# A change to a kernel

A Trainium2 kernel in Tile. Each change is traced through the code before it is run; then its result is given, and at the end why.

## The inputs

From the reference program:

~~~python
D_MODEL = 2048
BATCH = 1
SEQ = 512
DEPTH = 1
POOL_WINDOWS = (2, 4, 8, 16)
POOL_GROUPS = 4
POOL_GROUP_DIM = D_MODEL // 16
POOL_WIDTH = POOL_GROUPS * POOL_GROUP_DIM
GDN_HEAD_DIM = 128
GDN_HEADS = (3 * D_MODEL // 8) // GDN_HEAD_DIM
GDN_WIDTH = GDN_HEADS * GDN_HEAD_DIM
GDN_CONV = 4
GDN_CHUNK = 64
LRU_BLOCK_DIM = 128
LRU_WIDTH = D_MODEL - POOL_WIDTH - GDN_WIDTH
LRU_BLOCKS = LRU_WIDTH // LRU_BLOCK_DIM
LRU_CONV = 4
LRU_C = 8.0
IN_SIZES = (POOL_WIDTH, GDN_WIDTH, GDN_WIDTH, GDN_WIDTH, GDN_WIDTH, GDN_HEADS, GDN_HEADS, LRU_WIDTH, LRU_WIDTH)
IN_COLS = POOL_WIDTH + 4 * GDN_WIDTH + 2 * GDN_HEADS + 2 * LRU_WIDTH
D_FF = 3 * D_MODEL
FFN_CONV = 3
EPS = 1e-6
kernel_name = 'hymba_pool_gdn_rglru_convffn'
_drawn_inputs = setup_inputs
def setup_inputs(seed: int = 0) -> dict:
    key = jax.random.key(seed)
    ks = jax.random.split(key, 24)
    f32 = jnp.float32
    L = DEPTH
    nrm = lambda k, shape, sc: jax.random.normal(k, shape, f32) * sc
    gain = lambda k, shape: 1.0 + 0.02 * jax.random.normal(k, shape, f32)
    dt = jnp.exp(jax.random.uniform(ks[8], (L, GDN_HEADS), f32, np.log(1e-3), np.log(1e-1)))
    a0 = jax.random.uniform(ks[17], (L, LRU_WIDTH), f32, 0.9, 0.999) ** (1.0 / LRU_C)
    return {
        'x': nrm(ks[0], (BATCH, SEQ, D_MODEL), 1.0),
        'norm1_w': gain(ks[1], (L, D_MODEL)),
        'w_in': nrm(ks[2], (L, D_MODEL, IN_COLS), D_MODEL ** -0.5),
        'pool_w': nrm(ks[3], (L, POOL_GROUPS, POOL_GROUP_DIM, POOL_GROUP_DIM), POOL_GROUP_DIM ** -0.5),
        'pool_b': nrm(ks[4], (L, POOL_GROUPS, POOL_GROUP_DIM), 0.01),
        'pool_scale': 0.5 + 0.05 * jax.random.normal(ks[5], (L, POOL_WIDTH), f32),
        'gdn_conv_w': nrm(ks[6], (L, GDN_CONV, 3 * GDN_WIDTH), GDN_CONV ** -0.5),
        'gdn_a_log': jnp.log(jax.random.uniform(ks[7], (L, GDN_HEADS), f32, 1.0, 16.0)),
        'gdn_dt_bias': dt + jnp.log(-jnp.expm1(-dt)),
        'gdn_norm_w': gain(ks[9], (L, GDN_HEAD_DIM)),
        'lru_conv_w': nrm(ks[10], (L, LRU_CONV, LRU_WIDTH), LRU_CONV ** -0.5),
        'lru_conv_b': nrm(ks[11], (L, LRU_WIDTH), 0.01),
        'lru_wa': nrm(ks[12], (L, LRU_BLOCKS, LRU_BLOCK_DIM, LRU_BLOCK_DIM), LRU_BLOCK_DIM ** -0.5),
        'lru_ba': nrm(ks[13], (L, LRU_WIDTH), 0.01),
        'lru_wx': nrm(ks[14], (L, LRU_BLOCKS, LRU_BLOCK_DIM, LRU_BLOCK_DIM), LRU_BLOCK_DIM ** -0.5),
        'lru_bx': nrm(ks[15], (L, LRU_WIDTH), 0.01),
        'lru_lambda': jnp.log(a0 / (1.0 - a0)),
        'w_out': nrm(ks[16], (L, D_MODEL, D_MODEL), D_MODEL ** -0.5),
        'norm2_w': gain(ks[18], (L, D_MODEL)),
        'ffn_up': nrm(ks[19], (L, D_MODEL, 2 * D_FF), D_MODEL ** -0.5),
        'ffn_conv_w': nrm(ks[20], (L, FFN_CONV, D_FF), FFN_CONV ** -0.5),
        'ffn_down': nrm(ks[21], (L, D_FF, D_MODEL), D_FF ** -0.5),
        'final_norm_w': gain(ks[22], (D_MODEL,)),
    }
def setup_inputs(seed=0):
    import zlib
    import numpy as np
    out = dict(_drawn_inputs(seed))
    spreads = {}
    factors = {'norm1_w': 3.662,
     'pool_b': 64.0,
     'gdn_norm_w': 6.837,
     'lru_conv_b': 2.936,
     'lru_ba': 64.0,
     'lru_bx': 64.0,
     'norm2_w': 11.508,
     'final_norm_w': 7.944,
     'pool_scale': 6.437}
    for name, (base, spread) in spreads.items():
        noise = np.random.default_rng([zlib.crc32(name.encode()), seed]).standard_normal(out[name].shape)
        drawn = base * np.exp(spread * noise) if base else spread * noise
        out[name] = __import__('jax').numpy.asarray(drawn.astype(out[name].dtype))
    for name, factor in factors.items():
        out[name] = (out[name] * factor).astype(out[name].dtype)
    return out
~~~

## The kernel

This version passes the check below. Parts that the changes do not touch are left out, as marked.

~~~python
from contextlib import ExitStack
import numpy as np
import concourse.bass as bass
import concourse.tile as tile
from concourse import mybir
F32 = mybir.dt.float32
F32R = mybir.dt.float32r
BF16 = mybir.dt.bfloat16
I32 = mybir.dt.int32
AF = mybir.ActivationFunctionType
ALU = mybir.AluOpType
AX = mybir.AxisListType
PSUM = bass.MemoryType.PSUM
DRAM = bass.MemoryType.DRAM
P = 128
S = 512
D = 2048
KT = D // P
NC = S // P
H = 6
NB = 6
NG = 4
WINS = (2, 4, 8, 16)
NFF = 48
EPS = 1e-6
NT = 11
NW = 4
_W = [("gcw", 72), ("lcw", 24), ("lcb", 6), ("lba", 6), ("lbx", 6), ("lam", 6), ("pb", 4), ("psc", 4),
      ("gnw", 1), ("fcw", 144), ("n2", 16), ("nf", 16)]
COL = {}
_o = 0
for _n, _w in _W:
    COL[_n] = _o
    _o += _w
NPRM = _o
U0, Q0, K0, V0, Z0, A0, XR0, GR0 = 0, 512, 1280, 2048, 2816, 3584, 3596, 4364
COL0 = {"u": U0, "q": Q0, "k": K0, "v": V0, "z": Z0, "xr": XR0, "gr": GR0}
ORDER = []
for _p in (0, 2, 4):
    ORDER += [("k", _p), ("k", _p + 1), ("q", _p), ("q", _p + 1), ("xr", _p), ("gr", _p),
              ("v", _p), ("v", _p + 1), ("xr", _p + 1), ("gr", _p + 1)]
ORDER += [("u", _g) for _g in range(NG)] + [("z", _h) for _h in range(H)]
UNITS = [(_k, _i, COL0[_k] + P * _i) for _k, _i in ORDER]
NU = len(UNITS)
KORDER = [0, 1, 2, 3] + [10 + i for i in range(6)] + [4 + i for i in range(6)]
G = 2
T_R, T_S, T_T, T_L = 0.216, 0.218, 0.109, 0.858
INV_WAIT = 22.0
DOWN_GAP = 1.2
ND = 4
NWARM = 8
MANUAL = {mybir.EngineType.PE, mybir.EngineType.SP}
def bc(ap, n):
    return ap.unsqueeze(2).broadcast_to([ap.shape[0], ap.shape[1], n])
class Body:
    def __init__(self, tc, io):
        self.tc, self.nc, self.io = tc, tc.nc, io
        self.now, self.cos, self.polling = 0.0, [], False
    def spawn(self, gen):
        self.cos.append([self.now, gen])
        self.poll()
    def poll(self):
        if self.polling:
            return
        self.polling = True
        for co in list(self.cos):
            if co[0] <= self.now and co in self.cos:
                try:
                    d = next(co[1])
                    co[0] = self.now + d
                except StopIteration:
                    self.cos.remove(co)
        self.polling = False
    def step(self, dt):
        self.now += dt
        self.poll()
    def ensure(self, cond):
        while not cond():
            self.now = max(self.now, min(c[0] for c in self.cos))
            self.poll()
    def mm_s(self, out, lhsT, rhs):
        self.nc.tensor.matmul(out, lhsT, rhs, start=True, stop=True)
        self.now += T_S
    def tr_s(self, out, in_):
        self.nc.tensor.transpose(out, in_, self.ident)
        self.now += T_T
    def rsqrt(self, out, a, tag, n, iters=3):
        nc = self.nc
        y = self.sm.tile([P, n], F32, tag=f"rs_y{n}", name=f"{tag}_y", bufs=3)
        t = self.sm.tile([P, n], F32, tag=f"rs_t{n}", name=f"{tag}_t", bufs=3)
        nc.vector.tensor_scalar(t.bitcast(I32), a.bitcast(I32), 1, None, op0=ALU.logical_shift_right)
        nc.vector.tensor_scalar(y.bitcast(I32), t.bitcast(I32), -1, 0x5F3759DF, op0=ALU.mult, op1=ALU.add)
        for i in range(iters):
            nc.vector.scalar_tensor_tensor(out=t, in0=y, scalar=-0.5, in1=y, op0=ALU.mult, op1=ALU.mult)
            nc.vector.tensor_tensor(out=t, in0=t, in1=a, op=ALU.mult)
            nc.vector.scalar_tensor_tensor(out=out if i == iters - 1 else y, in0=t, scalar=1.5, in1=y,
                                           op0=ALU.add, op1=ALU.mult)
    def softplus(self, pool, out, x, n, tag, sign=1.0):
        nc = self.nc
        ab = pool.tile([P, n], F32, tag=f"{tag}a", name=f"{tag}_abs")
        u = pool.tile([P, n], F32, tag=f"{tag}u", name=f"{tag}_u")
        s = pool.tile([P, n], F32, tag=f"{tag}s", name=f"{tag}_s")
        z = pool.tile([P, n], F32, tag=f"{tag}z", name=f"{tag}_z")
        nc.vector.tensor_scalar(ab, x, -1.0, None, op0=ALU.mult)
        nc.vector.tensor_tensor(out=u, in0=ab, in1=x, op=ALU.min)
        nc.scalar.activation(u, u, AF.Exp)
        nc.vector.tensor_scalar(s, u, 2.0, None, op0=ALU.add)
        nc.vector.reciprocal(s, s)
# ... lines 109 to 117 left out
    def token_rstd(self, ssum, pool, tag, out):
        nc = self.nc
        n = ssum.shape[1] // P
        pt = self.aux.tile([P, S], F32, tag="aux", name=f"ps_{tag}")
# ... lines 122 to 124 left out
        ms = pool.tile([P, n], F32, tag=f"ms{n}", name=f"ms_{tag}")
        nc.vector.tensor_scalar(ms, pt[:, 0:n], 1.0 / D, EPS, op0=ALU.mult, op1=ALU.add)
        rt = pool.tile([P, n], F32, tag=f"rt{n}", name=f"rt_{tag}")
        self.rsqrt(rt, ms, tag, n)
        yield 3.5
        ps = self.aux.tile([P, S], F32, tag="aux", name=f"{tag}_ps")
# ... lines 131 to 134 left out
    def prep(self, src, name, pre="w"):
        nc = self.nc
        raw = self.wp.tile([P, 1024], F32, tag="raw", name=f"raw_{name}", bufs=3)
        nc.sync.dma_start(out=raw, in_=src)
        pool, n = (self.wp, NW) if pre == "w" else (self.wd, ND)
        hi = pool.tile([P, 1024], F32R, tag=pre + "hi", name=f"hi_{name}", bufs=n)
        lo = pool.tile([P, 1024], F32R, tag=pre + "lo", name=f"lo_{name}", bufs=n)
        nc.scalar.copy(out=hi, in_=raw)
        nc.vector.tensor_tensor(out=lo, in0=raw, in1=hi.bitcast(F32), op=ALU.subtract)
        return hi, lo
    def prep_half(self, src, i, name):
        return self.prep(src[:, 8 * i:8 * i + 8, :].rearrange("p k c -> p (k c)"), f"{name}_{i}")
    def prep_unit(self, src, name):
        return [self.prep_half(src, i, name) for i in range(2)]
    def mm3(self, ps, hi, lo, sl, a, b, start, stop):
        nc = self.nc
        nc.tensor.matmul(ps, hi[:, sl], a, start=start, stop=False)
        nc.tensor.matmul(ps, hi[:, sl], b, start=False, stop=False)
        nc.tensor.matmul(ps, lo[:, sl], a, start=False, stop=stop)
    def gemm(self, units, ah, al, before=None):
        for kt in range(KT):
            if before is not None:
                before(kt)
            sl = slice((kt % 8) * P, (kt % 8) * P + P)
            for ps, wts in units:
                hi, lo = wts[kt // 8]
                self.mm3(ps, hi, lo, sl, ah[kt], al[kt], kt == 0, kt == KT - 1)
                self.step(3 * T_R)
    def prm(self, name, i=0):
        return self.prmt[:, COL[name] + i:COL[name] + i + 1]
    def square_into(self, ssum, x, pool, d, tag, bufs, eng):
        nc = self.nc
        if d == 0:
            nc.scalar.activation(ssum, x, AF.Square)
            return
        sq = pool.tile([P, ssum.shape[1]], F32, tag=tag, name=f"sq{d}", bufs=bufs)
        nc.scalar.activation(sq, x, AF.Square)
        eng.tensor_tensor(out=ssum, in0=ssum, in1=sq, op=ALU.add)
    def split(self, x, n, name, scale=None):
        nc = self.nc
        h = self.ap_.tile([P, S], F32R, tag=f"ah{n}", name=f"{name}h{n}")
        l = self.ap_.tile([P, S], F32R, tag=f"al{n}", name=f"{name}l{n}")
        if scale is None:
            nc.scalar.copy(out=h, in_=x)
            nc.vector.tensor_tensor(out=l, in0=x, in1=h.bitcast(F32), op=ALU.subtract)
        else:
            nc.scalar.activation(h, x, AF.Copy, scale=scale)
            nc.vector.scalar_tensor_tensor(out=l, in0=x, scalar=scale, in1=h.bitcast(F32),
                                           op0=ALU.mult, op1=ALU.subtract)
        return h, l
    def run(self):
        tc, nc, io = self.tc, self.nc, self.io
        with ExitStack() as ctx:
            pool = lambda name, **k: ctx.enter_context(tc.tile_pool(name=name, **k))
# ... lines 189 to 196 left out
            self.prmt = cp.tile([P, NPRM], F32, name="prmt")
            cst = cp.tile([P, 4, P], F32, name="cst")
# ... lines 199 to 202 left out
    def psum(self, name):
        return self.mm.tile([P, S], F32, tag="mm", name=name)
    def auxt(self, name):
        return self.aux.tile([P, NC, P], F32, tag="aux", name=name)
    def tmp(self, name, shape=None):
        return self.tp.tile(shape or [P, S], F32, tag="t", name=name, bufs=NT)
    def in_phase(self):
        tc, nc, io = self.tc, self.nc, self.io
        with ExitStack() as ctx:
            pool = lambda name, **k: ctx.enter_context(tc.tile_pool(name=name, **k))
# ... lines 213 to 215 left out
            self.tp = pool("tp", bufs=1)
            self.hd = {h: {} for h in range(H)}
            self.pr = {p: {} for p in range(H // 2)}
            self.lh, self.y = {}, {}
# ... lines 220 to 222 left out
            wab = g1.tile([P, KT, 12], F32, name="wab")
            wab2 = [self.gp.tile([P, 8, P], F32R, tag=("LT", "T")[i], name=f"wab2_{i}", bufs=1) for i in range(2)]
            ssum = g1.tile([P, S], F32, name="ssum1")
# ... lines 226 to 229 left out
            n1 = g1.tile([P, KT], F32, name="n1")
            warm = self.tmp("warm")
            nc.vector.memset(warm.bitcast(BF16), 0.0)
            pw = self.auxt("ps_warm").rearrange("p c d -> p (c d)")
            for i in range(NWARM):
                nc.tensor.matmul(pw, warm.bitcast(BF16)[:, 0:P], warm.bitcast(BF16)[:, 0:S], start=True, stop=True)
            def x_tile(kt):
# ... lines 237 to 274 left out
            self.rstd = g1.tile([P, S], F32, name="rstd1b")
            self.rcnt = g1.tile([P, NG, 16], F32, name="rcnt")
# ... lines 277 to 282 left out
            for n in range(2, NU):
                ps = self.psum(f"ps_u{n}")
                self.gemm([(ps, wts.pop(n))], ah, al)
                if n + 2 < NU:
                    wts[n + 2] = self.prep_unit(io["w_in"][n + 2], f"in{n + 2}")
                else:
                    out_w[n + 2 - NU] = [self.prep_half(io["w_out"][n + 2 - NU], 0, f"o{n + 2 - NU}")]
                self.start(n, ps)
                if n == NU - 3:
                    for b in range(NB):
                        self.ensure(lambda: 10 + b in self.y)
                        t = self.gp.tile([P, S], F32, tag=("kbT", "qT")[b % 2], name=f"yr{b}", bufs=3)
                        nc.sync.dma_start(out=t, in_=self.y[10 + b])
# ... lines 296 to 299 left out
            def take(kt):
                for n in range(len(self.ah), min(KT, kt + 3)):
                    k = KORDER[n]
                    if n > kt and k not in self.y:
                        break
                    self.ensure(lambda: k in self.y)
                    h, l = self.split(self.y[k], n, "y")
                    self.ah.append(h)
                    self.al.append(l)
# ... lines 309 to 312 left out
    def start(self, n, ps):
        kind, i, _ = UNITS[n]
        if kind in ("k", "q", "v"):
            self.spawn(self.gdn_front(kind, i, ps))
            if kind == "k" and i % 2 == 1:
                self.spawn(self.gdn_pair(i // 2))
            if kind == "v":
                self.spawn(self.gdn_scan(i))
        elif kind == "xr":
            self.spawn(self.lru_front(i, ps))
        elif kind == "gr":
            self.spawn(self.lru_gate(i, ps))
        elif kind == "z":
            self.spawn(self.z_gate(i, ps))
        else:
            self.spawn(self.pool_mixer(i, ps))
    def evac(self, ps, name):
        x1 = self.tmp(f"x1_{name}")
        self.nc.vector.tensor_tensor(out=x1, in0=ps, in1=self.rstd, op=ALU.mult)
        return x1
    def conv(self, x1, out, wname, i, K, bias=None):
        nc = self.nc
        w = lambda k: self.prm(wname, i * K + k)
        if bias is None:
            nc.scalar.activation(out, x1, AF.Copy, scale=w(K - 1))
        else:
            nc.scalar.activation(out, x1, AF.Identity, bias=bias, scale=w(K - 1))
        for d in range(1, K):
            nc.vector.scalar_tensor_tensor(out=out[:, d:], in0=x1[:, :S - d], scalar=w(K - 1 - d), in1=out[:, d:],
                                           op0=ALU.mult, op1=ALU.add)
    def gdn_gates(self, ssum, psab):
        nc, g1, io = self.nc, self.g1, self.io
        n = NC * H
        sel = g1.tile([P, 12], F32, name="sel")
        nc.sync.dma_start(out=sel, in_=io["sel"])
        hb = g1.tile([P, 2, H], F32, name="hb")
        nc.sync.dma_start(out=hb, in_=io["hb"].broadcast_to([P, 2, H]))
        abT = self.tmp("abT")
        nc.scalar.copy(out=abT, in_=psab)
        yield 1.5
        yield from self.token_rstd(ssum, g1, "n1", self.rstd)
        self.norm_ready = True
        pst = self.aux.tile([P, S], F32, tag="aux", name="ps_ab")
        for c in range(NC):
            nc.tensor.matmul(pst[:, c * 12:(c + 1) * 12], abT[:, c * P:(c + 1) * P], sel, start=True, stop=True)
            self.now += 0.43
        ab = g1.tile([P, NC, 12], F32, name="ab")
        nc.vector.tensor_tensor(out=ab, in0=pst[:, :NC * 12].rearrange("p (c h) -> p c h", c=NC),
                                in1=bc(self.rtok, 12), op=ALU.mult)
        t3 = lambda nm: g1.tile([P, NC, H], F32, name=nm)
        f2 = lambda t: t.rearrange("p c h -> p (c h)")
        beta, g, x, ea = t3("beta"), t3("g"), t3("gx"), g1.tile([P, 1, H], F32, name="ea")
        nc.vector.tensor_tensor(out=x, in0=ab[:, :, 0:H], in1=hb[:, 1:2, :].broadcast_to([P, NC, H]), op=ALU.add)
        nc.scalar.activation(beta, ab[:, :, H:2 * H], AF.Sigmoid)
        nc.scalar.activation(ea, hb[:, 0:1, :], AF.Exp)
        self.softplus(g1, f2(g), f2(x), n, "spg")
        nc.vector.scalar_tensor_tensor(out=g, in0=g, scalar=-1.0, in1=ea.broadcast_to([P, NC, H]),
                                       op0=ALU.mult, op1=ALU.mult)
        yield 17.0
        psg = self.aux.tile([P, S], F32, tag="aux", name="ps_g")
        nc.tensor.matmul(psg[:, 0:n], self.upper, f2(g), start=True, stop=True)
        nc.tensor.matmul(psg[:, n:2 * n], self.ones, f2(g), start=True, stop=True)
        self.now += 0.9
        G = g1.tile([P, 2, NC, H], F32, name="G")
        nc.vector.tensor_copy(G.rearrange("p a c h -> p (a c h)"), psg[:, 0:2 * n])
        eG = g1.tile([P, 2, NC, H], F32, name="eG")
        nc.scalar.activation(eG.rearrange("p a c h -> p (a c h)"), G.rearrange("p a c h -> p (a c h)"), AF.Exp)
        eD = t3("eD")
        nc.vector.tensor_tensor(out=eD, in0=G[:, 1], in1=G[:, 0], op=ALU.subtract)
        nc.scalar.activation(f2(eD), f2(eD), AF.Exp)
        neG = t3("neG")
        nc.vector.tensor_scalar(f2(neG), eG[:, 0].rearrange("p c h -> p (c h)"), -1.0, None, op0=ALU.mult)
        self.gg, self.G, self.eGl, self.eG, self.neG, self.eD, self.beta = g, G[:, 0], eG[:, 1], eG[:, 0], neG, eD, beta
        self.gates_ready = True
    def wait(self, cond, d=0.7):
        while not cond():
            yield d
    def gdn_front(self, kind, h, ps):
        nc, gp = self.nc, self.gp
        blk = {"q": 0, "k": 6, "v": 12}[kind] + h
        hd = self.hd[h]
        yield from self.wait(lambda: hasattr(self, "norm_ready"))
        x1 = self.evac(ps, f"{kind}{h}")
        cv = self.tmp(f"cv_{kind}{h}")
        self.conv(x1, cv, "gcw", blk, 4)
        if kind == "v":
            t = self.tmp(f"vT{h}")
        else:
            t = gp.tile([P, S], F32, tag=f"{kind}T", name=f"{kind}T{h}", bufs=3 if kind == "q" else 2)
        nc.scalar.activation(t, cv, AF.Silu)
        yield 9.5
        yield from self.wait(lambda: self.gates_ready)
        tok = self.auxt(f"tok_{kind}{h}")
        for c in range(NC):
            self.tr_s(tok[:, c, :], t[:, c * P:(c + 1) * P])
        if kind == "v":
            bv = gp.tile([P, NC, P], F32, tag="bv", name=f"bv{h}", bufs=2)
            nc.vector.tensor_tensor(out=bv, in0=tok, in1=bc(self.beta[:, :, h], P), op=ALU.mult)
            hd["bv"] = bv
            return
        sq = self.tmp(f"sq_{kind}{h}", [P, NC, P])
        ss = gp.tile([P, NC], F32, tag=f"ss_{kind}", name=f"ss_{kind}{h}", bufs=2)
        for c in range(NC):
            nc.scalar.activation(sq[:, c, :], tok[:, c, :], AF.Square, accum_out=ss[:, c:c + 1])
        nc.vector.tensor_scalar(ss, ss, EPS, None, op0=ALU.add)
        r = gp.tile([P, NC], F32, tag=f"r_{kind}", name=f"r_{kind}{h}", bufs=4)
        self.rsqrt(r, ss, f"r_{kind}{h}", NC)
        if kind == "q":
            nc.vector.tensor_scalar(r, r, float(P) ** -0.5, None, op0=ALU.mult)
            hd["rq"], hd["q"] = r, t
            yield from self.wait(lambda: "ft" in hd)
            pa = self.auxt(f"ps_at{h}")
            for c in range(NC):
                self.mm_s(pa[:, c, :], hd["k"][:, c * P:(c + 1) * P], t[:, c * P:(c + 1) * P])
            at = gp.tile([P, NC, P], F32, tag="at", name=f"at{h}", bufs=2)
            nc.vector.tensor_tensor(out=at, in0=pa, in1=hd["ft"], op=ALU.mult)
            hd["at"] = at
            return
        br = gp.tile([P, NC], F32, tag="br", name=f"br{h}", bufs=2)
        nc.vector.tensor_tensor(out=br, in0=r, in1=self.beta[:, :, h], op=ALU.mult)
        kb = self.tmp(f"kb{h}", [P, NC, P])
        nc.vector.tensor_tensor(out=kb, in0=tok, in1=bc(br, P), op=ALU.mult)
        dr = gp.tile([P, NC], F32, tag="dr", name=f"dr{h}", bufs=2)
        nc.vector.tensor_tensor(out=dr, in0=r, in1=self.eD[:, :, h], op=ALU.mult)
        kd = gp.tile([P, NC - 1, P], F32, tag="kd", name=f"kd{h}", bufs=3)
        nc.vector.tensor_tensor(out=kd, in0=tok[:, 0:NC - 1, :], in1=bc(dr[:, 0:NC - 1], P), op=ALU.mult)
        hd["kd"] = kd
        pg = self.auxt(f"ps_gb{h}")
        for c in range(NC):
            self.mm_s(pg[:, c, :], self.gg[:, c, h:h + 1].broadcast_to([P, P]), self.upper)
        ft = gp.tile([P, NC, P], F32, tag="ft", name=f"ft{h}", bufs=2)
        for c in range(NC):
            nc.vector.scalar_tensor_tensor(out=ft[:, c, :], in0=pg[:, c, :], scalar=self.G[:, c, h:h + 1],
                                           in1=self.mask, op0=ALU.subtract, op1=ALU.min)
        nc.scalar.activation(ft, ft, AF.Exp)
        nc.gpsimd.tensor_tensor(out=ft, in0=ft, in1=bc(r, P), op=ALU.mult)
        yield 9.0
        pk = self.auxt(f"ps_kb{h}")
        for c in range(NC):
            self.tr_s(pk[:, c, :], kb[:, c, :])
        kbT = gp.tile([P, NC, P], F32, tag="kbT", name=f"kbT{h}", bufs=3)
        nc.scalar.copy(out=kbT, in_=pk)
        yield 2.5
        pr = self.pr[h // 2]
        if "LT" not in pr:
            pr["LT"] = gp.tile([P, 2 * NC, P], F32, tag="LT", name=f"LT{h // 2}", bufs=1)
        pk = self.auxt(f"ps_kk{h}")
        for c in range(NC):
            self.mm_s(pk[:, c, :], t[:, c * P:(c + 1) * P], kbT[:, c, :])
        nc.vector.tensor_tensor(out=pr["LT"][:, (h % 2) * NC:(h % 2 + 1) * NC, :], in0=pk, in1=ft, op=ALU.mult)
        hd["k"], hd["kbT"], hd["ft"] = t, kbT, ft
    def gdn_pair(self, p):
        nc, gp = self.nc, self.gp
        hs = (2 * p, 2 * p + 1)
        yield from self.wait(lambda: all("ft" in self.hd[h] for h in hs))
        LT = self.pr[p]["LT"]
        d1 = self.dr.tile([4, 2 * NC, 32, 32], F32, tag="d1", name=f"d1_{p}", bufs=2)
        for b in range(4):
            nc.gpsimd.dma_start(out=d1[b].rearrange("n s c -> s n c"),
                                in_=LT[32 * b:32 * b + 32, :, 32 * b:32 * b + 32])
        ll = gp.tile([32, 32, 32], F32, tag="T", name=f"ll{p}", bufs=1)
        nc.gpsimd.dma_start(out=ll.rearrange("p s c -> p (s c)"), in_=d1.rearrange("b n s c -> (b n) (s c)"))
        tl = gp.tile([32, 32, 32], F32, tag="TT", name=f"tl{p}", bufs=1)
        nc.gpsimd.memset(tl, 0.0)
        nc.gpsimd.memset(tl.rearrange("p s c -> p (s c)")[:, 0:1024:33], 1.0)
        tm = gp.tile([32, 256], F32, tag="tm", name=f"tm{p}", bufs=1)
        for j in range(31):
            m = 31 - j
            t = tm[:, :m * (j + 1)].rearrange("p (a b) -> p a b", a=m)
            nc.gpsimd.tensor_tensor(out=t, in0=bc(ll[:, j, j + 1:32], j + 1),
                                    in1=tl[:, j:j + 1, 0:j + 1].broadcast_to([32, m, j + 1]), op=ALU.mult)
            nc.gpsimd.tensor_tensor(out=tl[:, j + 1:32, 0:j + 1], in0=tl[:, j + 1:32, 0:j + 1], in1=t,
                                    op=ALU.subtract)
            yield 1.0
        d2 = self.dr.tile([4, 2 * NC, 32, 32], F32, tag="d2", name=f"d2_{p}", bufs=2)
        nc.gpsimd.dma_start(out=d2.rearrange("b n s c -> (b n) (s c)"), in_=tl.rearrange("p s c -> p (s c)"))
        T = gp.tile([P, 2 * NC, P], F32, tag="T", name=f"T{p}", bufs=1)
        nc.gpsimd.memset(T, 0.0)
        for b in range(4):
            nc.gpsimd.dma_start(out=T[32 * b:32 * b + 32, :, 32 * b:32 * b + 32],
                                in_=d2[b].rearrange("n s c -> s n c"))
        yield INV_WAIT
        TT = gp.tile([P, 2 * NC, P], F32, tag="TT", name=f"TT{p}", bufs=1)
        self.tc.keep_in_program_order(
            nc.vector.transpose(TT.rearrange("p n c -> p (n c)"), T.rearrange("p n c -> p (n c)")))
        self.pr[p]["TT"] = TT
        for h in hs:
            s = slice((h % 2) * NC, (h % 2 + 1) * NC)
            self.spawn(self.tri_inverse(h, LT[:, s, :], T[:, s, :], TT[:, s, :]))
    def tri_inverse(self, h, LT, T, TT):
        nc = self.nc
        for lev in (32, 64):
            px = self.auxt(f"ps_x{h}_{lev}")
            for c in range(NC):
                self.mm_s(px[:, c, :], LT[:, c, :], T[:, c, :])
            X = self.tmp(f"X{h}_{lev}", [P, NC, P])
            nc.scalar.copy(out=X, in_=px)
            yield 4.0
            py = self.auxt(f"ps_yt{h}_{lev}")
            for c in range(NC):
                self.mm_s(py[:, c, :], X[:, c, :], TT[:, c, :])
            if lev == 32:
                for r in (0, 64):
                    nc.vector.tensor_scalar(TT[r:r + 32, :, r + 32:r + 64], py[r:r + 32, :, r + 32:r + 64],
                                            -1.0, None, op0=ALU.mult)
                    for c in range(NC):
                        nc.vector.transpose(T[r + 32:r + 64, c, r:r + 32], TT[r:r + 32, c, r + 32:r + 64])
            else:
                nc.vector.tensor_scalar(TT[0:64, :, 64:P], py[0:64, :, 64:P], -1.0, None, op0=ALU.mult)
            yield 4.5
        self.hd[h]["TT"] = TT
    def gdn_scan(self, h):
        nc, gp = self.nc, self.gp
        hd = self.hd[h]
        yield from self.wait(lambda: all(k in hd for k in ("TT", "at", "bv")))
        TT, at, kbT, bv, kd, qT = hd["TT"], hd["at"], hd["kbT"], hd["bv"], hd["kd"], hd["q"]
        o = self.tmp(f"o{h}", [P, NC, P])
        mo = gp.tile([P, NC], F32, tag="mo", name=f"mo{h}", bufs=2)
        sq = self.tmp(f"sqo{h}", [P, NC, P])
        st = None
        small = lambda tag, nm: self.tp.tile([P, P], F32, tag=tag, name=nm, bufs=3)
        for c in range(NC):
            if c == 0:
                r = bv[:, 0, :]
            else:
                a = self.auxt(f"ps_s{h}_{c}")
                self.mm_s(a[:, 0, :], kbT[:, c, :], st)
                self.mm_s(a[:, 1, :], qT[:, c * P:(c + 1) * P], st)
                r = small("r", f"r{h}_{c}")
                nc.vector.scalar_tensor_tensor(out=r, in0=a[:, 0, :], scalar=self.neG[:, c, h:h + 1], in1=bv[:, c, :],
                                               op0=ALU.mult, op1=ALU.add)
                o1 = small("o1", f"o1{h}_{c}")
                nc.scalar.activation(o1, a[:, 1, :], AF.Copy, scale=self.eG[:, c, h:h + 1])
                yield 1.6
            b = self.auxt(f"ps_v{h}_{c}")
            self.mm_s(b[:, 0, :], TT[:, c, :], r)
            vn = small("vn", f"vn{h}_{c}")
            nc.scalar.copy(out=vn, in_=b[:, 0, :])
            yield 1.6
            if c < NC - 1:
                d = self.auxt(f"ps_d{h}_{c}")
                self.mm_s(d[:, 0, :], kd[:, c, :], vn)
                st2 = small("st", f"st{h}_{c}")
                if c == 0:
                    nc.vector.tensor_copy(st2, d[:, 0, :])
                else:
                    nc.vector.scalar_tensor_tensor(out=st2, in0=st, scalar=self.eGl[:, c, h:h + 1], in1=d[:, 0, :],
                                                   op0=ALU.mult, op1=ALU.add)
                st = st2
            po = self.auxt(f"ps_o{h}_{c}")
            self.mm_s(po[:, 0, :], at[:, c, :], vn)
            if c == 0:
                nc.vector.tensor_copy(o[:, 0, :], po[:, 0, :])
            else:
                nc.vector.tensor_tensor(out=o[:, c, :], in0=po[:, 0, :], in1=o1, op=ALU.add)
            nc.scalar.activation(sq[:, c, :], o[:, c, :], AF.Square, accum_out=mo[:, c:c + 1])
            yield 1.8
        rq = hd["rq"]
        t = gp.tile([P, NC], F32, tag="mo2", name=f"mo2{h}", bufs=2)
        nc.vector.scalar_tensor_tensor(out=t, in0=rq, scalar=1.0 / P, in1=rq, op0=ALU.mult, op1=ALU.mult)
        nc.vector.tensor_tensor(out=mo, in0=mo, in1=t, op=ALU.mult)
        nc.vector.tensor_scalar(mo, mo, EPS, None, op0=ALU.add)
        fac = gp.tile([P, NC], F32, tag="fac", name=f"fac{h}", bufs=2)
        self.rsqrt(fac, mo, f"ro{h}", NC)
        nc.vector.tensor_tensor(out=fac, in0=fac, in1=rq, op=ALU.mult)
        nc.gpsimd.tensor_tensor(out=o, in0=o, in1=bc(fac, P), op=ALU.mult)
        yield 11.0
        pt = self.auxt(f"ps_ot{h}")
        for c in range(NC):
            self.tr_s(pt[:, c, :], o[:, c, :])
        yt = self.yp.tile([P, S], F32, name=f"y_gdn{h}")
        nc.scalar.activation(yt, pt.rearrange("p c d -> p (c d)"), AF.Copy, scale=self.prm("gnw"))
        hd["o"] = yt
    def z_gate(self, h, ps):
        nc, hd = self.nc, self.hd[h]
        x1 = self.evac(ps, f"z{h}")
        sz = self.tmp(f"sz{h}")
        nc.scalar.activation(sz, x1, AF.Silu)
        yield from self.wait(lambda: "o" in hd)
        nc.vector.tensor_tensor(out=hd["o"], in0=hd["o"], in1=sz, op=ALU.mult)
        self.y[4 + h] = hd["o"]
    def lru_consts(self):
        nc, g1 = self.nc, self.g1
        n = NB
        sp = g1.tile([P, n], F32, name="lsp")
        self.softplus(g1, sp, self.prmt[:, COL["lam"]:COL["lam"] + n], n, "spl", sign=-1.0)
        self.sc, self.nsc = g1.tile([P, n], F32, name="lsc"), g1.tile([P, n], F32, name="lnsc")
        nc.vector.tensor_scalar(self.sc, sp, -8.0, None, op0=ALU.mult)
        nc.vector.tensor_scalar(self.nsc, sp, 8.0, None, op0=ALU.mult)
    def lru_front(self, b, ps):
        nc, io = self.nc, self.io
        wl = self.gp.tile([P, 2, P], F32, tag="wl", name=f"wl{b}", bufs=2)
        nc.sync.dma_start(out=wl, in_=io["w_lru"][:, :, b, :])
        x1 = self.evac(ps, f"xr{b}")
        xc = self.tmp(f"xc{b}")
        self.conv(x1, xc, "lcw", b, 4, bias=self.prm("lcb", b))
        yield 8.0
        gates = []
        for gi, bn in enumerate(("lba", "lbx")):
            pg = self.aux.tile([P, S], F32, tag="aux", name=f"ps_l{b}_{gi}")
            nc.tensor.matmul(pg, wl[:, gi, :], xc, start=True, stop=True)
            self.now += T_L
            t = self.tmp(f"lg{b}_{gi}")
            nc.scalar.activation(t, pg, AF.Sigmoid, bias=self.prm(bn, b))
            gates.append(t)
        r, i = gates
        nc.gpsimd.tensor_tensor(out=i, in0=i, in1=xc, op=ALU.mult)
        a = self.tmp(f"la{b}")
        nc.scalar.activation(a, r, AF.Exp, scale=self.sc[:, b:b + 1])
        nc.scalar.activation(r, r, AF.Tanh, scale=self.nsc[:, b:b + 1])
        a2 = self.tmp(f"la2{b}")
        nc.gpsimd.tensor_tensor(out=a2, in0=a, in1=a, op=ALU.mult)
        nc.vector.scalar_tensor_tensor(out=a2, in0=a2, scalar=1.0, in1=r, op0=ALU.add, op1=ALU.mult)
        nc.scalar.activation(a2, a2, AF.Sqrt)
        nc.vector.memset(a2[:, 0:1], 1.0)
        nc.vector.tensor_tensor(out=i, in0=i, in1=a2, op=ALU.mult)
        hh = self.tmp(f"lh{b}")
        nc.vector.tensor_tensor_scan(out=hh, data0=a, data1=i, initial=0.0, op0=ALU.mult, op1=ALU.add)
        self.lh[b] = hh
    def lru_gate(self, b, ps):
        nc = self.nc
        x1 = self.evac(ps, f"gr{b}")
        nc.scalar.activation(x1, x1, AF.Gelu_apprx_tanh)
        yield from self.wait(lambda: b in self.lh)
        yl = self.tmp(f"yl{b}")
        nc.vector.tensor_tensor(out=yl, in0=self.lh[b], in1=x1, op=ALU.mult)
        y = self.dr.tile([P, S], F32, name=f"y_lru{b}")
        nc.gpsimd.dma_start(out=y, in_=yl)
        self.y[10 + b] = y
    def pool_mixer(self, g, ps):
        nc = self.nc
        win = WINS[g]
        wp = self.gp.tile([P, P], F32, tag="wl", name=f"wp{g}", bufs=2)
        nc.sync.dma_start(out=wp, in_=self.io["w_pool"][:, g, :])
        u = self.evac(ps, f"u{g}")
        s, k = u, 1
        while k < win:
            s2 = self.tmp(f"pl{g}_{k}")
            nc.scalar.copy(out=s2[:, :k], in_=s[:, :k])
            nc.vector.tensor_tensor(out=s2[:, k:], in0=s[:, k:], in1=s[:, :S - k], op=ALU.add)
            s, k = s2, 2 * k
        d = self.tmp(f"pd{g}")
        nc.vector.scalar_tensor_tensor(out=d, in0=s, scalar=1.0 / win, in1=u, op0=ALU.mult, op1=ALU.subtract)
        nc.vector.tensor_tensor(out=d[:, :win], in0=s[:, :win], in1=self.rcnt[:, g, :win], op=ALU.mult)
        nc.vector.tensor_tensor(out=d[:, :win], in0=d[:, :win], in1=u[:, :win], op=ALU.subtract)
        yield 6.0
        pp = self.aux.tile([P, S], F32, tag="aux", name=f"ps_p{g}")
        nc.tensor.matmul(pp, wp, d, start=True, stop=True)
        self.now += T_L
        y = self.gp.tile([P, S], F32, tag=("kT", "ft")[g % 2], name=f"y_pool{g}", bufs=2)
        nc.vector.tensor_scalar(y, pp, self.prm("pb", g), self.prm("psc", g), op0=ALU.add, op1=ALU.mult)
        self.y[g] = y
    def out_phase(self):
        tc, nc, io = self.tc, self.nc, self.io
        with ExitStack() as ctx:
            pool = lambda name, **k: ctx.enter_context(tc.tile_pool(name=name, **k))
# ... lines 669 to 673 left out
            for d in range(KT):
                if d % 2 == 0:
                    t = xp.tile([P, 2, S], F32, name=f"acc{d}")
# ... lines 677 to 679 left out
            ssum = g2.tile([P, S], F32, tag="ssum", name="ssum2")
            rstd = g2.tile([P, S], F32, tag="rstd", name="rstd2")
            ah, al = [], []
            def out_done(d, ps):
                nc.vector.tensor_tensor(out=acc[d], in0=acc[d], in1=ps, op=ALU.add)
                self.square_into(ssum, acc[d], fp, d, "v1", 2, nc.gpsimd)
            def take(kt):
                while len(ah) < min(KT, kt + 3):
                    d = len(ah)
                    h, l = self.split(acc[d], d, "m", self.prm("n2", d))
                    ah.append(h)
                    al.append(l)
            def norm2():
                yield 5.0
                yield from self.token_rstd(ssum, g2, "n2", rstd)
            out_done(0, self.first_out[0])
            out_done(1, self.first_out[1])
            wts = self.out_w
            up = {}
            for d in range(2, KT):
                ps = self.psum(f"ps_o{d}")
                self.gemm([(ps, wts[d])], self.ah, self.al)
                if d + 2 < KT:
                    wts.append(self.prep_unit(io["w_out"][d + 2], f"o{d + 2}"))
                else:
                    up[d + 2 - KT] = self.prep_unit(io["w_up"][0, d + 2 - KT], f"up{d + 2 - KT}")
                out_done(d, ps)
            gh, gl = {}, {}
            def up_weights(n):
                if n < 2 * NFF:
                    up[n] = self.prep_unit(io["w_up"][n // 2, n % 2], f"up{n}")
            def down_weights(j0, i):
                return [self.prep(io["w_down"][j][:, 1024 * i:1024 * i + 1024], f"d{j}_{i}", "d")
                        for j in range(j0, j0 + G)]
            def down_tile(j0, wd, d, sl):
                ps = self.aux.tile([P, S], F32, tag="aux", name=f"ps_d{j0}_{d}")
                n = sl.stop - sl.start
                wsl = slice((d % 8) * P, (d % 8) * P + P)
                for i in range(G):
                    hi, lo = wd[i]
                    self.mm3(ps[:, :n], hi, lo, wsl, gh[j0 + i][:, sl], gl[j0 + i][:, sl], i == 0, i == G - 1)
                self.now += 3 * G * T_R * n / S
                nc.vector.tensor_tensor(out=acc[d][:, sl], in0=acc[d][:, sl], in1=ps[:, :n], op=ALU.add)
            def down(j0):
                yield 6.0
                for d in range(KT):
                    if d % 8 == 0:
                        wd = down_weights(j0, d // 8)
                        yield 2.0
                    down_tile(j0, wd, d, slice(0, S))
                    yield DOWN_GAP
            def glu(j, pg):
                x1 = fp.tile([P, S], F32, tag="x1", name=f"fx{j}", bufs=2)
                nc.vector.tensor_tensor(out=x1, in0=pg, in1=rstd, op=ALU.mult)
                cv = fp.tile([P, S], F32, tag="cv", name=f"fc{j}", bufs=1)
                self.conv(x1, cv, "fcw", j, 3)
                nc.scalar.activation(cv, cv, AF.Gelu_apprx_tanh)
                return cv
            def glu2(j, cv, pv):
                v1 = fp.tile([P, S], F32, tag="v1", name=f"fv{j}", bufs=2)
                nc.vector.tensor_tensor(out=v1, in0=pv, in1=rstd, op=ALU.mult)
                nc.vector.tensor_tensor(out=v1, in0=v1, in1=cv, op=ALU.mult)
                gh[j] = fp.tile([P, S], F32R, tag="gh", name=f"gh{j}", bufs=4)
                gl[j] = fp.tile([P, S], F32R, tag="gl", name=f"gl{j}", bufs=4)
                nc.scalar.copy(out=gh[j], in_=v1)
                nc.vector.tensor_tensor(out=gl[j], in0=v1, in1=gh[j].bitcast(F32), op=ALU.subtract)
            for j in range(NFF):
                if j == 0:
# ... lines 748 to 753 left out
                    cv = glu(j, pg)
                else:
                    pg = self.psum(f"ps_g{j}")
                    self.gemm([(pg, up.pop(2 * j))], ah, al)
# ... lines 758 to 763 left out
                if j % G == G - 1 and j < NFF - 1:
                    self.ensure(lambda: not self.cos)
                    self.spawn(down(j - G + 1))
            self.ensure(lambda: not self.cos)
            j0 = NFF - G
            wl = [down_weights(j0, i) for i in range(2)]
            HS = S // 2
            NP, ND_ = (2, 6), 10
            s3 = g2.tile([P, 2, HS], F32, tag="ssum", name="ssum3")
            r3 = g2.tile([P, 2, HS], F32, tag="rstd", name="rstd3")
            pts, norm_row = {}, {}
            AFTER = 9
            ctx.enter_context(tc.manual_schedule(engines={mybir.EngineType.DVE, mybir.EngineType.Activation,
                                                          mybir.EngineType.Pool}))
            def sums(t, parts, last=False):
                first = t not in pts
                if first:
                    pts[t] = self.mm.tile([P, S], F32, tag="mm", name=f"ps_n3_{t}")
                for i, q in enumerate(parts):
                    for c in range(HS // P):
                        nc.tensor.matmul(pts[t][:, c:c + 1], q[:, c * P:(c + 1) * P], self.ones[:, 0:1],
                                         start=first and i == 0 and c == 0, stop=last and i == len(parts) - 1,
                                         skip_group_check=True)
                        self.now += 0.21
            def finish(t, late):
                sl = slice(t * HS, (t + 1) * HS)
                for d in range(ND_, KT):
                    nc.scalar.activation(acc[d][:, sl], acc[d][:, sl], AF.Copy, scale=self.prm("nf", d))
                yield 4.0 if t == 0 else 0.5
                n = HS // P
                sums(t, late[-2:] + [s3[:, t, :]], last=True)
                pt = pts[t]
                ms = g2.tile([P, n], F32, tag=f"ms{n}", name=f"ms3_{t}", bufs=2)
                nc.vector.tensor_scalar(ms, pt[:, 0:n], 1.0 / D, EPS, op0=ALU.mult, op1=ALU.add)
                rt = g2.tile([P, n], F32, tag=f"rt{n}", name=f"rt3_{t}", bufs=2)
                self.rsqrt(rt, ms, f"n3_{t}", n)
                yield 3.0
                ps = self.aux.tile([P, S], F32, tag="aux", name=f"n3_ps{t}")
# ... lines 802 to 805 left out
            def scale(t, e):
                sl = slice(t * HS, (t + 1) * HS)
                a = acc[e][:, sl]
                if e < ND_:
                    nc.vector.scalar_tensor_tensor(out=a, in0=a, scalar=self.prm("nf", e), in1=norm_row[t][:, 0:HS],
                                                   op0=ALU.mult, op1=ALU.mult)
                else:
                    nc.gpsimd.tensor_tensor(out=a, in0=a, in1=r3[:, t, :], op=ALU.mult)
                if e % 2:
                    nc.sync.dma_start(out=io["outT"][:, e - 1:e + 1, sl], in_=acc2[e // 2][:, :, sl])
            for t in range(2):
                sl = slice(t * HS, (t + 1) * HS)
                late, ps8, n8 = [], {}, 8 if t == 0 else 0
                def part(d, i):
                    hi, lo = wl[d // 8][i]
                    wsl = slice((d % 8) * P, (d % 8) * P + P)
                    self.mm3(ps8[d][:, :HS], hi, lo, wsl, gh[j0 + i][:, sl], gl[j0 + i][:, sl], i == 0, i == G - 1)
                    self.step(3 * T_R * HS / S)
                def parts(ds):
                    for d in ds:
                        pl, tag = (self.mm, "mm") if d % 2 else (self.aux, "aux")
                        ps8[d] = pl.tile([P, S], F32, tag=tag, name=f"ps_e{t}_{d}")
                        part(d, 0)
                    for d in ds:
# ... lines 830 to 833 left out
                        q = self.ap_.tile([P, HS], F32, tag=("ah", "al")[t] + str(d), name=f"sq3_{t}_{d}")
# ... lines 835 to 838 left out
                        if d < KT - NP[t]:
                            nc.gpsimd.tensor_tensor(out=s3[:, t, :], in0=s3[:, t, :], in1=q, op=ALU.add)
                        else:
                            late.append(q)
                            if len(late) > 2:
                                sums(t, late[-3:-2])
                        if t == 1 and d > AFTER:
                            self.ensure(lambda: 0 in norm_row)
                            scale(0, d - AFTER - 1)
                            if d - AFTER - 1 + ND_ < KT:
# ... lines 849 to 856 left out
                self.spawn(finish(t, late))
            self.ensure(lambda: not self.cos)
            for e in (0, 1, 10, 2, 3, 11, 4, 5, 12, 6, 7, 13, 8, 9, 14, 15):
                scale(1, e)
def _layout(inputs):
    c = np.ascontiguousarray
    a = {k: np.asarray(v) for k, v in inputs.items()}
    ch = lambda v: v.reshape(-1, P).T
    r = {}
    x = a["x"][0]
# ... lines 867 to 876 left out
    r["w_pool"] = c(a["pool_w"][0].transpose(1, 0, 2))
    taps = lambda v: v.reshape(v.shape[0], -1, P).transpose(2, 1, 0).reshape(P, -1)
    cols = {"gcw": taps(a["gdn_conv_w"][0]), "lcw": taps(a["lru_conv_w"][0]), "lcb": ch(a["lru_conv_b"][0]),
            "lba": ch(a["lru_ba"][0]), "lbx": ch(a["lru_bx"][0]), "lam": ch(a["lru_lambda"][0]),
# ... lines 881 to 896 left out
def kernel(**inputs):
    import concourse.bacc as bacc
    from concourse.bass_utils import run_bass_kernel_spmd
    nc = bacc.Bacc("TRN2", target_bir_lowering=False, num_devices=1)
    arrays, io = {}, {}
    for name, v in _layout(inputs).items():
        arrays[f"in_{name}"] = v
        io[name] = nc.dram_tensor(f"in_{name}", v.shape, mybir.dt.from_np(v.dtype), kind="ExternalInput").ap()
    io["outT"] = nc.dram_tensor("outT", (P, KT, S), F32, kind="ExternalOutput").ap()
# ... lines 906 to 911 left out
~~~

## The check

Each version is built for the chip and then run in the instruction-level simulator with its race detector on. The run must end, and the outputs must be finite and agree with the reference within bounds. A version can fail by a data race, a semaphore race, a deadlock, NaN or inf, wrong values, a read of memory that it has not written, or a refusal by the build. The simulator fills memory that was never written with NaN and refuses most reads of bytes that still belong to an earlier tile. Tile gives a tile its slot at its first write; tiles of one tag take their slots in the order in which the code first writes them, while other ready work may be reordered; a deadlock over slots is found when the kernel is built.

## Change 1, to the kernel above

~~~diff
--- before.py
+++ after.py
@@ -48,7 +48,7 @@
 INV_WAIT = 22.0
 DOWN_GAP = 1.2
 ND = 4
-NWARM = 8
+NWARM = 14
 MANUAL = {mybir.EngineType.PE, mybir.EngineType.SP}
 def bc(ap, n):
     return ap.unsqueeze(2).broadcast_to([ap.shape[0], ap.shape[1], n])
@@ -395,13 +395,16 @@
         x1 = self.evac(ps, f"{kind}{h}")
         cv = self.tmp(f"cv_{kind}{h}")
         self.conv(x1, cv, "gcw", blk, 4)
+        has = lambda g, key: g < 0 or key in self.hd[g]
         if kind == "v":
             t = self.tmp(f"vT{h}")
         else:
+            yield from self.wait(lambda: has(h - 2, "at") if kind == "k" else has(h - 3, "o"))
             t = gp.tile([P, S], F32, tag=f"{kind}T", name=f"{kind}T{h}", bufs=3 if kind == "q" else 2)
         nc.scalar.activation(t, cv, AF.Silu)
-        yield 9.5
+        yield 12.0
         yield from self.wait(lambda: self.gates_ready)
+        yield from self.wait(lambda: has(h - 3, "o") if kind == "k" else has(h - 2, "o"))
         tok = self.auxt(f"tok_{kind}{h}")
         for c in range(NC):
             self.tr_s(tok[:, c, :], t[:, c * P:(c + 1) * P])
@@ -446,7 +449,7 @@
                                            in1=self.mask, op0=ALU.subtract, op1=ALU.min)
         nc.scalar.activation(ft, ft, AF.Exp)
         nc.gpsimd.tensor_tensor(out=ft, in0=ft, in1=bc(r, P), op=ALU.mult)
-        yield 9.0
+        yield 10.5
         pk = self.auxt(f"ps_kb{h}")
         for c in range(NC):
             self.tr_s(pk[:, c, :], kb[:, c, :])
@@ -454,6 +457,7 @@
         nc.scalar.copy(out=kbT, in_=pk)
         yield 2.5
         pr = self.pr[h // 2]
+        yield from self.wait(lambda: h < 2 or all("TT" in self.hd[g] for g in (h // 2 * 2 - 2, h // 2 * 2 - 1)))
         if "LT" not in pr:
             pr["LT"] = gp.tile([P, 2 * NC, P], F32, tag="LT", name=f"LT{h // 2}", bufs=1)
         pk = self.auxt(f"ps_kk{h}")
@@ -465,6 +469,7 @@
         nc, gp = self.nc, self.gp
         hs = (2 * p, 2 * p + 1)
         yield from self.wait(lambda: all("ft" in self.hd[h] for h in hs))
+        yield from self.wait(lambda: p == 0 or all("o" in self.hd[h - 2] for h in hs))
         LT = self.pr[p]["LT"]
         d1 = self.dr.tile([4, 2 * NC, 32, 32], F32, tag="d1", name=f"d1_{p}", bufs=2)
         for b in range(4):
@@ -507,7 +512,7 @@
                 self.mm_s(px[:, c, :], LT[:, c, :], T[:, c, :])
             X = self.tmp(f"X{h}_{lev}", [P, NC, P])
             nc.scalar.copy(out=X, in_=px)
-            yield 4.0
+            yield 5.0
             py = self.auxt(f"ps_yt{h}_{lev}")
             for c in range(NC):
                 self.mm_s(py[:, c, :], X[:, c, :], TT[:, c, :])
@@ -519,7 +524,7 @@
                         nc.vector.transpose(T[r + 32:r + 64, c, r:r + 32], TT[r:r + 32, c, r + 32:r + 64])
             else:
                 nc.vector.tensor_scalar(TT[0:64, :, 64:P], py[0:64, :, 64:P], -1.0, None, op0=ALU.mult)
-            yield 4.5
+            yield 5.5
         self.hd[h]["TT"] = TT
     def gdn_scan(self, h):
         nc, gp = self.nc, self.gp
@@ -543,12 +548,12 @@
                                                op0=ALU.mult, op1=ALU.add)
                 o1 = small("o1", f"o1{h}_{c}")
                 nc.scalar.activation(o1, a[:, 1, :], AF.Copy, scale=self.eG[:, c, h:h + 1])
-                yield 1.6
+                yield 2.4
             b = self.auxt(f"ps_v{h}_{c}")
             self.mm_s(b[:, 0, :], TT[:, c, :], r)
             vn = small("vn", f"vn{h}_{c}")
             nc.scalar.copy(out=vn, in_=b[:, 0, :])
-            yield 1.6
+            yield 2.4
             if c < NC - 1:
                 d = self.auxt(f"ps_d{h}_{c}")
                 self.mm_s(d[:, 0, :], kd[:, c, :], vn)
@@ -566,7 +571,7 @@
             else:
                 nc.vector.tensor_tensor(out=o[:, c, :], in0=po[:, 0, :], in1=o1, op=ALU.add)
             nc.scalar.activation(sq[:, c, :], o[:, c, :], AF.Square, accum_out=mo[:, c:c + 1])
-            yield 1.8
+            yield 2.4
         rq = hd["rq"]
         t = gp.tile([P, NC], F32, tag="mo2", name=f"mo2{h}", bufs=2)
         nc.vector.scalar_tensor_tensor(out=t, in0=rq, scalar=1.0 / P, in1=rq, op0=ALU.mult, op1=ALU.mult)
@@ -606,7 +611,7 @@
         x1 = self.evac(ps, f"xr{b}")
         xc = self.tmp(f"xc{b}")
         self.conv(x1, xc, "lcw", b, 4, bias=self.prm("lcb", b))
-        yield 8.0
+        yield 10.0
         gates = []
         for gi, bn in enumerate(("lba", "lbx")):
             pg = self.aux.tile([P, S], F32, tag="aux", name=f"ps_l{b}_{gi}")
~~~

### Trace

1. The hunks in order.
- `NWARM` 8 to 14: more matmuls into `pw`, an aux bank.
- `gdn_front`: new helper `has`. A wait before `t` (tags `kT` 2 slots, `qT` 3) and a wait before `tok` (aux); yield 9.5 to 12.0.
- `gdn_front`, k path: yield 9.0 to 10.5, and a wait before `LT` (1 slot).
- `gdn_pair`: a wait before `d1`, `ll` (tag `T`, 1 slot) and `tl` (tag `TT`, 1 slot).
- `tri_inverse`, `gdn_scan`, `lru_front`: longer yields, which move only the emission order.
- No shape, index, dtype or hand-written semaphore changes.

2. Warm-up. `for i in range(NWARM)` writes the same `pw` from the zeroed `warm`, each with `start=True, stop=True`. Fourteen overwrites of one bank leave what eight left. TensorE matmuls start and complete in program order, as the Trainium skill's tensor engine page states. Nothing accumulates.

3. Names. `has(g, key)` reads `self.hd[g]`, built for all six heads; `g < 0` is tested first, so `hd[-1]` is never reached. Key `"at"` is set by the q path, `"o"` by the end of `gdn_scan`, and `"TT"` by `tri_inverse` in `self.hd`. All are the names the waits test. For kind v, the second wait takes the else branch, `has(h - 2, "o")`.

4. Can these generator waits form a cycle, so that `ensure` never ends? Pair 0: h-2 and h-3 are negative for heads 0 and 1, and `h < 2` and `p == 0` pass. Head 2: k needs at0 and TT0/TT1; q and v need o0. Head 3: k needs at1, o0 and TT0/TT1; q needs o0 then o1; v needs o1. Pair 1 needs o0 and o1. Heads 4 and 5 need at2/at3, o1/o2, o2/o3 and TT2/TT3. Every new wait points to an earlier pair, and the old wait for `"ft"` points from q to the k of the same head. No cycle.

5. Do the gp tags agree with the waits? `kT` of head h reuses h-2, whose last reader is the at matmul; the first wait asks for that. `qT`, `kbT` and `kd` reuse h-3, last read in the scan; the `"o"` waits cover them. `at` and `bv` reuse h-2, covered by o(h-2). `LT` is read by `tri_inverse`, and `"TT"` of both heads is set after that. `T` and `TT` of the previous pair are read up to the scan's c=3, covered by o of both heads. Each next writer is now emitted after its slot's last reader.

6. Holding tiles across waits: tag `t` has 11 slots. A q5 waiting for o2 holds `cv_q5`; v4 and v5 hold `vT4` and `vT5`. A rough clock is needed. One gemm unit is 16·3·0.216 = 10.4, plus extras. Let t0 be the end of units 0 and 1.
- Gates finish near t0+27 and pair 0 begins near t0+46.
- A pair takes about 31·1.35 + 22 = 64 to the transpose and 27 for two levels. The scan to `o` takes about 46, so the pair takes about 137.
- The next k tail adds about 16, so a cycle is about 154.
So o0/o1 come near t0+184, o2/o3 near t0+338, and pair 2 starts near t0+354.

7. The worst point for `t` is just before t0+338. At most it holds `cv_q5`, `vT4`, `vT5`, o2, sqo2, o3 and sqo3, which is 7. xr5 arrives near t0+329 and its gate part ten later. Even with all 7 pinned, xc, lg0, lg1 and la make 11. `xc` leaves after the Pool multiply and gives la2 its slot; r leaves after the a2 operation and gives `hh` its slot. Those releases rest on Pool, ACT and DVE operations, none on a later PE instruction. The peak is then at most 11 of 11, with progress.

8. Pool mixers reuse `kT` and `ft`. y_pool0 is emitted near t0+357 and needs kT4 free: at4 comes after o2, near t0+339. y_pool2, near t0+380, needs kT5: at5 comes near t0+355. kT5 and ft5 are first written earlier. These close with margins near 20.

9. The sharpest place is at `n == NU - 3`: `t = self.gp.tile(... tag=("kbT", "qT")[b % 2] ... bufs=3)` followed by `nc.sync.dma_start(out=t, in_=self.y[10 + b])`. SP and PE are in `MANUAL`, apparently kept in program order. yr4 needs the `kbT` slot of head 5 and yr5 the `qT` slot of head 5; both are last read at c=3 of scan 5. The out weights `out_w[0]` and `out_w[1]` are loaded on SP after these DMAs. Could an out-projection matmul be emitted on PE before scan 5 reaches c=3? Then PE would wait for SP and SP for PE. The weights of units 38 and 39 are safe: `wts[n + 2] = ...` at n=36 and n=37 precedes the yr loop.

10. Test of that order.
- Scan 5's c=3 reads fall near pair 2's start + 64 + 27 + 25, about t0+354+117 = t0+471.
- Unit 39 ends at t0 + 38·10.37 = 394 plus PE extras. Six heads at about 12 give 72, less about 2 still to come; LRU gives 10.3, pools 3.4, the gates a few more. The sum is near 88, so t0+482.
The reads come about 11 before the first out matmul. The margin is thin: the yield rounding could move it by a similar amount. `take` ensures `y` in KORDER, whose first ten entries need no GDN head, so it would not rescue a late scan at kt=0. The call of the first out gemm is in the left-out part of `in_phase`.

11. z gates: z4 and z5 hold `sz` until `o`; at most two are pinned beside o4, sqo4, o5 and sqo5, well within 11. In the generators that the diff changes, aux banks are written and drained inside each segment, so no new wait holds an aux tile across a yield.

12. Races and values. The diff alters no access and Tile makes every semaphore, so reordered emission keeps each tile's writer and readers. DRAM tiles `d1` and `d2` are used in pair order. No NaN source or unwritten read appears.

13. Weighing. The only serious path to failure is the slot deadlock of step 9: `yr4`/`yr5` against scan 5, closed by the clock of step 10 with about 11 units to spare. For the `gp` tags of step 5 the new waits put each slot's last reader ahead of the next head's or pair's writer. The forecast is a pass, with a build-time deadlock as the alternative.

Verdict before the run: it passes the check (chance of passing: 66 in 100).

### Result

The version passed the check.

## Why change 1 passed

A near version deadlocked:

~~~text
DeadlockException: Deadlock detected!
Tile tl1_1989 (needed by I-1990, InstMemset from kernel.py::476) is waiting for a slot of tag 'TT' of pool 'gp' (bufs=1); all of that tag's slots are held by TT0_1544.
Tile kd3_1831 (needed by I-1832, InstTensorTensor from kernel.py::438) is waiting for a slot of tag 'kd' of pool 'gp' (bufs=3); all of that tag's slots are held by kd0_777, kd1_823, kd2_1661.
Tile hi_in15_1_2059 (needed by I-2061, InstTensorCopy from kernel.py::142) is waiting for a slot of tag 'whi' of pool 'wts' (bufs=4); all of that tag's slots are held by hi_in13_1_1703, hi_in14_0_1869, hi_in14_1_1875, hi_in15_0_2053.
[cut]
~~~

From that version to this one:

~~~diff
--- before.py
+++ after.py
@@ -396,11 +396,14 @@
         cv = self.tmp(f"cv_{kind}{h}")
         self.conv(x1, cv, "gcw", blk, 4)
+        has = lambda g, key: g < 0 or key in self.hd[g]
         if kind == "v":
             t = self.tmp(f"vT{h}")
         else:
+            yield from self.wait(lambda: has(h - 2, "at") if kind == "k" else has(h - 3, "o"))
             t = gp.tile([P, S], F32, tag=f"{kind}T", name=f"{kind}T{h}", bufs=3 if kind == "q" else 2)
         nc.scalar.activation(t, cv, AF.Silu)
         yield 12.0
         yield from self.wait(lambda: self.gates_ready)
+        yield from self.wait(lambda: has(h - 3, "o") if kind == "k" else has(h - 2, "o"))
         tok = self.auxt(f"tok_{kind}{h}")
         for c in range(NC):
@@ -455,4 +458,5 @@
         yield 2.5
         pr = self.pr[h // 2]
+        yield from self.wait(lambda: h < 2 or all("TT" in self.hd[g] for g in (h // 2 * 2 - 2, h // 2 * 2 - 1)))
         if "LT" not in pr:
             pr["LT"] = gp.tile([P, 2 * NC, P], F32, tag="LT", name=f"LT{h // 2}", bufs=1)
@@ -466,4 +470,5 @@
         hs = (2 * p, 2 * p + 1)
         yield from self.wait(lambda: all("ft" in self.hd[h] for h in hs))
+        yield from self.wait(lambda: p == 0 or all("o" in self.hd[h - 2] for h in hs))
         LT = self.pr[p]["LT"]
         d1 = self.dr.tile([4, 2 * NC, 32, 32], F32, tag="d1", name=f"d1_{p}", bufs=2)
~~~

The stretched yields shift when each head's code is emitted, so the small-`bufs` `gp` tags are the weak place. PE and SP are listed in `MANUAL`; the trace's reading that they keep program order fits the near version's message. If a matmul that must wait for a new tile is written before the matmuls that read the slot's old tile, the queue stops on itself.

The near version has the same yields where the printed context shows them, but not the four waits. Its message says `tl1` waits for the single `TT` slot, held by `TT0`, and `kd3` for a `kd` slot held by `kd0`, `kd1` and `kd2`. `TT0` and `kd0` are last read in pair 0's scans, so pair 1 was written too early. The `whi` line is likely the same stalled PE queue holding weight slots.

In this version `all("o" in self.hd[h - 2] for h in hs)` stands before `ll` and `tl`, and `has(h - 3, "o")` stands before a k head's `tok` and so before `kd`. `hd["o"]` is set only after the scan has emitted every read of `TT` and `kd`. The new waits point only to earlier pairs, and the older ones form no cycle, so they end. The rule comes from the code and the message.

On a chip. No chip run of this version is shown, and a pass in the simulator leaves that open.

The trace in hindsight. The forecast was right. Step 5 decided it: its `T`/`TT` and `kd` lines are the two slots in the near version's message. Step 4 shows that the waits end.
Step 10 slips in its first sum: 64 + 27 + 25 is 116, not 117, so by its own figures the reads fall at t0+470 and the margin is 12; its 88 and t0+482 do add up, and both ends are estimates built on step 6's clock. Step 5 is false about `T`: the scan reads only `TT`, and `T` is last read in `tri_inverse`, which the wait for `"o"` covers as well. The pass shows no deadlock there but does not confirm the 11 units.
Steps 6, 7, 8 and 10 rest on that guessed clock, and the order that step 9 asks about rests on a left-out call in `in_phase`. The pass settles the doubt over `yr4` and `yr5` for this build only.

To carry over. When yields or waits move emission in a kernel with manually ordered queues, check for each small-`bufs` tag that no matmul that must wait for the new tile, directly or through another ordered queue, is written before the matmuls that read the slot's old tile. Waiting for the code emitting the old tile's last read before the new tile's first write gives this, if these waits point only to work that can finish without them.
